# A change to a kernel

A Trainium2 kernel in raw Bass. Each change is traced through the code before it is run; then its result is given, and at the end why.

## The inputs

From the reference program:

~~~python
D_MODEL = 1024
BATCH = 1
SEQ = 1024
DEPTH = 1
DEC_BATCH = 1
DEC_SEQ = 32
PAST_LEN = 512
CHUNK = 64
N_META = 16
D_RG = 1024
N_RG_HEADS = 16
RG_HEAD_DIM = D_RG // N_RG_HEADS
RG_CONV = 4
RG_C = 8.0
D_CV = 1024
CV_CONV = 31
D_MIX = D_RG + D_CV
D_IN = 2 * D_RG + 3 * D_CV
EPS = 1e-6
kernel_name = 'hymba_rglru_conformer_stream_step'
_drawn_inputs = setup_inputs
def setup_inputs(seed: int = 0) -> dict:
    key = jax.random.key(seed)
    ks = jax.random.split(key, 24)
    f32 = jnp.float32
    nrm = lambda k, s, sc: jax.random.normal(k, s, f32) * sc
    u = jax.random.uniform(ks[12], (DEPTH, D_RG), f32, 0.9, 0.999)
    a0 = u ** (1.0 / RG_C)
    lam = jnp.log(a0) - jnp.log1p(-a0)
    return {
        'x_prompt': nrm(ks[0], (BATCH, SEQ, D_MODEL), 1.0),
        'x_sample': nrm(ks[1], (DEC_BATCH, DEC_SEQ, D_MODEL), 1.0),
        'state_rg_h': nrm(ks[2], (DEPTH, DEC_BATCH, D_RG), 0.5),
        'state_rg_conv': nrm(ks[3], (DEPTH, DEC_BATCH, RG_CONV - 1, D_RG), 1.0),
        'state_cv_conv': nrm(ks[4], (DEPTH, DEC_BATCH, CV_CONV - 1, D_CV), 0.5),
        'meta_tokens': nrm(ks[5], (N_META, D_MODEL), 1.0),
        'pre_norm_g': 1.0 + nrm(ks[6], (DEPTH, D_MODEL), 0.02),
        'w_in': nrm(ks[7], (DEPTH, D_MODEL, D_IN), D_MODEL ** -0.5),
        'rg_conv_w': nrm(ks[8], (DEPTH, RG_CONV, D_RG), RG_CONV ** -0.5),
        'rg_conv_b': nrm(ks[9], (DEPTH, D_RG), 0.02),
        'rg_wa': nrm(ks[10], (DEPTH, N_RG_HEADS, RG_HEAD_DIM, RG_HEAD_DIM), RG_HEAD_DIM ** -0.5),
        'rg_ba': nrm(ks[11], (DEPTH, D_RG), 0.02),
        'rg_wx': nrm(ks[13], (DEPTH, N_RG_HEADS, RG_HEAD_DIM, RG_HEAD_DIM), RG_HEAD_DIM ** -0.5),
        'rg_bx': nrm(ks[14], (DEPTH, D_RG), 0.02),
        'rg_lambda': lam,
        'cv_conv_w': nrm(ks[15], (DEPTH, CV_CONV, D_CV), CV_CONV ** -0.5),
        'cv_conv_b': nrm(ks[16], (DEPTH, D_CV), 0.02),
        'cv_ln_g': 1.0 + nrm(ks[17], (DEPTH, D_CV), 0.02),
        'cv_ln_b': nrm(ks[18], (DEPTH, D_CV), 0.02),
        'cv_w_pw2': nrm(ks[19], (DEPTH, D_CV, D_CV), D_CV ** -0.5),
        'cv_b_pw2': nrm(ks[20], (DEPTH, D_CV), 0.02),
        'w_out': nrm(ks[21], (DEPTH, D_MIX, D_MODEL), D_MIX ** -0.5),
        'post_norm_g': 1.0 + nrm(ks[22], (DEPTH, D_MODEL), 0.02),
    }
def setup_inputs(seed=0):
    import zlib
    import numpy as np
    out = dict(_drawn_inputs(seed))
    spreads = {}
    factors = {'rg_ba': 8.0,
     'rg_bx': 8.0,
     'cv_conv_b': 2.737,
     'cv_ln_g': 4.788,
     'cv_ln_b': 5.623,
     'cv_b_pw2': 3.459,
     'post_norm_g': 3.99}
    for name, (base, spread) in spreads.items():
        noise = np.random.default_rng([zlib.crc32(name.encode()), seed]).standard_normal(out[name].shape)
        drawn = base * np.exp(spread * noise) if base else spread * noise
        out[name] = __import__('jax').numpy.asarray(drawn.astype(out[name].dtype))
    for name, factor in factors.items():
        out[name] = (out[name] * factor).astype(out[name].dtype)
    return out
~~~

## The kernel

This version passes the check below. Parts that the changes do not touch are left out, as marked.

~~~python
from contextlib import ExitStack
import numpy as np
import concourse.bass as bass
from concourse import mybir
from concourse.alu_op_type import AluOpType as ALU
F32 = mybir.dt.float32
F32R = mybir.dt.float32r
ACT = mybir.ActivationFunctionType
P = 128
D = 1024
KT = D // P
META, SEQ, DEC = 16, 1024, 32
T = META + SEQ + DEC
TO = SEQ + DEC
# ... lines 15 to 17 left out
assert sum(n for _, n in XCH) == T and 3 * OCH == TO
# ... lines 19 to 22 left out
R_CH = R_LEN // 3
# ... lines 24 to 30 left out
C_LEN = SEQ + CPAD + DEC
C_SAMPLE = SEQ + CPAD
C_CH = C_LEN // 3
assert 3 * C_CH == C_LEN and META + C_LEN + CPAD == V_IN
P_CW, P_RW, P_RB, P_BA, P_BX, P_LAM, P_CB, P_LG, P_LB, P_B2, P_PG, P_H0, P_RS, P_CS = (
    0, 31, 35, 36, 37, 38, 39, 40, 41, 42, 43, 44, 45, 48)
PAR = P_CS + CPAD
Q_CW, Q_BA, Q_BX, Q_SP, Q_NSP = PAR, PAR + CW, PAR + CW + 1, PAR + CW + 2, PAR + CW + 3
PARQ = Q_NSP + 1
O_HP, O_HS, O_RP, O_RS, O_CP, O_CS = 0, 1, 2, 5, 8, 38
NOUT = O_CS + CPAD
# ... lines 42 to 49 left out
X_BANK = [0, 2, 4, 0, 2, 0, 2, 0, 2]
GAIN_BANK = 6
# ... lines 52 to 54 left out
MEAN_BANK, VAR_BANK = 5, 2
# ... lines 56 to 68 left out
LATE_PW, LATE_OUT = 0, KT
SQ_SLOT = [0, 1, 2, 3, 4, 1, 3, 1]
SQ_SUM = [0, 2, 4, 3]
HI_ACT, HI_DVE = [0, 1, 2, 4, 5, 7], [3, 6]
LO_POOL, LO_DVE = [1, 4, 6], [0, 2, 3, 5, 7]
DER_STEPS = 22
# ... lines 75 to 81 stand in the diff
          y_prompt, y_sample, rg_h_p, rg_c_p, cv_c_p, rg_h_s, rg_c_s, cv_c_s):
    top = [(nc.sbuf_base + 31) // 32 * 32]
    def take(nbytes):
        at = top[0]
        top[0] = at + (nbytes + 31) // 32 * 32
        assert top[0] <= nc.sbuf_usable_end, (top[0], nc.sbuf_usable_end)
        return at
    def at(name, shape, dt, offset):
        return nc.alloc_sbuf_tensor_at(name, [P] + shape, dt, offset=offset)
    def new(name, shape, dt=F32):
        return at(name, shape, dt, take(4 * int(np.prod(shape))))
    act_hi_at = top[0]
    act_hi = new("act_hi", [KT, T], F32R)
    act_lo = new("act_lo", [KT, T], F32R)
    conv_at = take(4 * KT * C_LEN)
    conv_out = at("conv_out", [KT, C_LEN], F32, conv_at)
    yc_lo = at("yc_lo", [KT, C_LEN], F32R, conv_at)
    wstage_at = take(2 * 4 * D)
    wstage = at("wstage", [2, KT, P], F32, wstage_at)
    w_hi = new("w_hi", [2, KT, P], F32R)
    w_lo = new("w_lo", [2, KT, P], F32R)
    w2_at = take(2 * 4 * D)
    w2_hi = at("w2_hi", [KT, P], F32R, w2_at)
    w2_lo = at("w2_lo", [KT, P], F32R, w2_at + 4 * D)
    par = new("par", [KT, PARQ])
    ident = new("ident", [P])
    mean_w = new("mean_w", [P])
    eps_col = new("eps_col", [1])
    WHI = [w_hi[:, 0], w_hi[:, 1], w2_hi[:, :, :]]
    WLO = [w_lo[:, 0], w_lo[:, 1], w2_lo[:, :, :]]
    arena = top[0]
    def phase(start):
        spot = [start]
        def put(name, shape, dt=F32):
# ... lines 116 to 118 left out
            return at(name, shape, dt, o)
# ... lines 120 to 132 left out
    rg_xl = at("rg_xl", [R_LEN], F32R, arena + 2 * 4 * R_LEN)
# ... lines 134 to 148 left out
    tanh_g = put("tanh_g", [T])
    cv_in = put("cv_in", [2, V_IN])
    csum = put("csum", [C_LEN])
    assert 4 * D <= 4 * R_LEN
    par_rows = at("par_rows", [D], F32, arena)
# ... lines 154 to 157 left out
    silu_l = at("silu_l", [2, TO], F32, cv_bufs)
    state_rows = at("state_rows", [D], F32, rstd_at)
    assert arena + 4 * KT * TO <= cv_bufs
    yr = at("yr", [KT, TO], F32, arena)
    yr_lo = at("yr_lo", [KT, TO], F32R, arena)
    put3, _ = phase(arena + 4 * KT * TO)
    o_tok = put3("o_tok", [9, D])
    rs_o = put3("rs_o", [2, 9])
    put4, spot = phase(w2_at)
    o_c = put4("o_c", [2, YCH[0][1]])
# ... lines 168 to 175 stand in the diff
    yr_spill = nc.dram_tensor("yr_spill", [KT, P, TO], F32, kind="Internal").ap()
    ctx = ExitStack()
    with ctx:
        def sem(name):
            return ctx.enter_context(nc.semaphore(name))
# ... lines 181 to 203 left out
        late_los = sem("late_los")
# ... lines 205 to 264 left out
        oproj = sem("oproj")
        half_done = sem("half_done")
        o_copied = sem("o_copied")
        o_sq = sem("o_sq")
        o_ssq = sem("o_ssq")
        ss_done = sem("ss_done")
        o_turned = sem("o_turned")
# ... lines 272 to 279 stand in the diff
        w_pw_v = cv_w_pw2.rearrange("d (k p) e -> p (d k) e", p=P)
        w_out_v = w_out.rearrange("d (h k p) e -> p (d h k) e", h=2, p=P)
        xp_v = x_prompt.rearrange("b t d -> (b t) d")
        xs_v = x_sample.rearrange("b t d -> (b t) d")
        first = P - META
        x_tiles = [[(0, meta_tokens, 0, META), (META, xp_v, 0, first)]]
        for t in range(1, 8):
            x_tiles.append([(0, xp_v, first + (t - 1) * P, P)])
        x_tiles.append([(0, xp_v, SEQ - META, META), (META, xs_v, 0, DEC)])
        x_rows = [P] * 8 + [META + DEC]
        NX = len(x_tiles)
        x_dmas = [len(t) for t in x_tiles]
# ... lines 292 to 299 stand in the diff
                   (P_RS, state_rg_conv[0, 0]), (P_CS, state_cv_conv[0, 0])]
        def hi_done(engine, k):
            if k in HI_DVE:
                engine.wait_ge(v_hi_dve, 2 * HI_DVE.index(k) + 2)
            else:
# ... lines 305 to 307 left out
        def _(sp):
            def load_x(t):
                for row, src, r0, n in x_tiles[t]:
                    if t >= 4:
                        sp.wait_ge(x_normed, t - 3)
                    sp.dma_start(x_in[row:row + n, t % 4, :], src[r0:r0 + n, :]).then_inc(x_loaded[t % 4], 16)
            def load_w(slot, src):
                sp.dma_start(wstage[:, slot], src).then_inc(w_loaded[slot], 16)
            def w_in_cols(s, c):
                return w_in_v[:, :, bass.ds(c * P + COLUMN[s] * D, P)]
# ... lines 318 to 336 left out
            def load_next(i, c0, k, cols):
# ... lines 338 to 340 left out
            def spill_silu(c):
                sp.wait_ge(gc_read, 2 * c + 2)
                after_reg_wait()
                sp.dma_start(silu_spill[bass.ds(c, 1)], silu_gc[:, :]).then_inc(sgc_out, 16)
            def spill_y(c):
                sp.wait_ge(y_done, 2 * c + 2)
                after_reg_wait()
                sp.dma_start(yr_spill[bass.ds(c, 1)], y_rg[:, :]).then_inc(yr_out, 16)
# ... lines 349 to 370 left out
            loop_loads(0, 6, last=True)
# ... lines 372 to 384 left out
            sp.wait_ge(late_los, LATE_PW + 1)
            load_w(0, w_pw_v[:, :, 2 * P:3 * P])
            sp.wait_ge(late_los, LATE_PW + 2)
            load_w(1, w_pw_v[:, :, 3 * P:4 * P])
            with sp.Fori(0, 2) as p:
                for h in range(2):
                    sp.wait_ge(yc, p * 2 + h + 1)
                    after_reg_wait()
                    sp.dma_start(silu_l[:, h], silu_spill[bass.ds(p * 2 + h + 2, 1)])\
                        .then_inc(silu_loaded[h], 16)
                    sp.wait_ge(late_los, p * 2 + LATE_PW + 3 + h)
                    after_reg_wait()
                    load_w(h, w_pw_v[:, :, bass.ds(p * (2 * P) + (h + 4) * P, P)])
# ... lines 398 to 400 left out
            sp.dma_start(yr[:, :, :], yr_spill.rearrange("k p t -> p k t")).then_inc(yr_in, 16)
            for h in range(2):
                sp.wait_ge(yc, 4 + h + 1)
                sp.dma_start(silu_l[:, h], silu_spill[6 + h]).then_inc(silu_loaded[h], 16)
                sp.wait_ge(late_los, LATE_PW + 7 + h)
                load_w(h, w_out_v[:, (1 - h) * KT:(2 - h) * KT, 0:P])
            with sp.Fori(1, KT) as e:
                for h in range(2):
# ... lines 409 to 432 stand in the diff
            pool.memset(ident[:, :], 0.0).then_inc(consts, 1)
            pool.memset(mean_w[:, :], 1.0 / D).then_inc(consts, 1)
            pool.memset(eps_col[:, :], EPS).then_inc(consts, 1)
            pool.memset(gate_h[:, :, :].bitcast(F32), 0.0).then_inc(consts, 1)
            pool.memset(gate_l[:, :, :].bitcast(F32), 0.0).then_inc(consts, 1)
# ... lines 438 to 440 left out
            TT = pool.tensor_tensor
            def take_wait():
                pool.sem_inc(pool_steps, 1)
            def w_lo_part(slot, stage, n):
                pool.wait_ge(w_his, n)
                TT(WLO[slot], wstage[:, stage], WHI[slot], ALU.subtract).then_inc(w_los, 1)
            def add_one(d):
                pool.wait_ge(g_read, 2 * d + 2)
                take_wait()
                pool.tensor_scalar(tanh_g[:, :], tanh_g[:, :], 1.0, None, ALU.add).then_inc(one_added, 1)
            def conv_input(d, b):
                pool.wait_ge(v_copied, 3 * d + 3)
                pool.wait_ge(one_added, d + 1)
                for lo, hi, src in ((CPAD, CPAD + META + SEQ, tanh_g[:, 0:META + SEQ]),
                                    (V_SAMPLE_IN, V_IN, tanh_g[:, META + SEQ:T])):
                    TT(cv_in[:, b, lo:hi], src, cv_in[:, b, lo:hi], ALU.mult).then_inc(glu_done, 1)
            def rg_low(c):
# ... lines 458 to 460 left out
                TT(rg_xl[:, :], rg_x[:, :], rg_xh[:, :], ALU.subtract).then_inc(rgxl, 1)
            def y_part(c, gr_reads=None):
                pool.wait_ge(h_done, 2 * c + 2)
                pool.wait_ge(gr_read, gr_reads or 2 * c + 2)
                TT(y_rg[:, 0:SEQ], rb[:, META:META + SEQ], y_rg[:, 0:SEQ], ALU.mult).then_inc(y_done, 1)
                TT(y_rg[:, SEQ:TO], rb[:, R_SAMPLE:R_SAMPLE + DEC], y_rg[:, SEQ:TO], ALU.mult)\
                    .then_inc(y_done, 1)
            def sum_channels(k):
# ... lines 469 to 472 left out
                TT(total, total, conv_out[:, bass.ds(k, 1), :], ALU.add).then_inc(csummed, 1)
            def lo_of(i, c0, k, slot):
                w_lo_part(slot, w_stage(c0, k), w_number(i, c0, k))
            def tile(i, c0, fst=False, last=False):
# ... lines 477 to 486 left out
                if not fst:
                    y_part(c - 1)
                    if isinstance(c, int) and c == 2:
                        pool.wait_ge(conv_done, 2)
                        TT(csum[:, :], conv_out[:, 0, :], conv_out[:, 1, :], ALU.add).then_inc(csummed, 1)
# ... lines 492 to 495 left out
            def load_par(rows):
                for row, src in rows:
                    pool.dma_start(par_rows[row:row + src.shape[0], :], src).then_inc(par_loaded, 16)
# ... lines 499 to 507 left out
            pool.memset(rg_in[:, R_SAMPLE_IN + DEC:R_IN + 1], 0.0).then_inc(pads, 1)
# ... lines 509 to 520 left out
            tile(0, 6, last=True)
# ... lines 522 to 525 left out
            def add_squares(n):
                a, b = SQ_SLOT[2 * n], SQ_SLOT[2 * n + 1]
                pool.wait_ge(squared, 2 * n + 2)
                TT(sqs[:, a, :], sqs[:, a, :], sqs[:, b, :], ALU.add).then_inc(sq_paired, 1)
            for n in range(3):
                add_squares(n)
            y_part(KT - 2)
            rg_low(KT - 1)
            pool.wait_ge(proj, 3 * N_IN)
            for k in LO_POOL:
                hi_done(pool, k)
                TT(act_lo[:, k, 0:SEQ], conv_out[:, k, 0:SEQ], act_hi[:, k, 0:SEQ],
                   ALU.subtract).then_inc(v_lo[0], 1)
                TT(act_lo[:, k, SEQ:TO], conv_out[:, k, C_SAMPLE:C_LEN], act_hi[:, k, SEQ:TO],
                   ALU.subtract).then_inc(v_lo[0], 1)
            y_part(KT - 1, 2 * KT + 1)
            pool.wait_ge(st_rows, 2)
            for dst, row, n in ((rg_h_p[0], O_HP, 1), (rg_h_s[0], O_HS, 1), (rg_c_p[0, 0], O_RP, RPAD),
                                (rg_c_s[0, 0], O_RS, RPAD), (cv_c_p[0, 0], O_CP, CPAD),
# ... lines 545 to 555 stand in the diff
                pe.matmul(out, wh, xh, start=start, stop=False)
                pe.matmul(out, wh, xl, start=False, stop=False)
                return pe.matmul(out, wl, xh, start=False, stop=stop)
            def chunk(s, j, bank=None, between={}):
                bank = BANK[s][j] if bank is None else bank
                c0, n = (META + j * OCH, OCH) if s in ("gr", "gc") else XCH[j]
                w = WSLOT[s]
                for k in range(KT):
                    mm = product(ps[:, bank, 0:n], WHI[w][:, k], WLO[w][:, k],
# ... lines 565 to 567 left out
                mm.then_inc(proj, 1)
            def turn_x(t):
                rows = x_rows[t]
# ... lines 571 to 573 left out
                elif t >= 3:
                    pe.wait_ge(x_lo, t - 2)
                for k in range(KT):
                    mm = pe.transpose(ps[:, X_BANK[t] + k // 4, k % 4 * P:k % 4 * P + rows],
                                      x_norm[0:rows, t % 2, k * P:(k + 1) * P], ident[0:rows, 0:rows])
                mm.then_inc(x_turned, 1)
            def gate_chunk(j, banks):
                for m, bank in enumerate(banks):
                    mm = product(ps[:, bank, 0:R_CH], gate_h[:, m], gate_l[:, m],
                                 rg_xh[:, j * R_CH:(j + 1) * R_CH], rg_xl[:, j * R_CH:(j + 1) * R_CH],
                                 True, True)
                    mm.then_inc(gates, 1)
# ... lines 586 to 650 left out
            for j in range(2):
                mm = pe.matmul(ps[:, GAIN_BANK + j, :], ones[0:1, :], g_row[0:1, j * 512:(j + 1) * 512],
# ... lines 653 to 662 left out
            for k in range(KT):
                mm = pe.transpose(ps[:, 7 * (k // 4), k % 4 * P:k % 4 * P + PAR],
# ... lines 665 to 691 left out
            for j in range(3):
                mm = pe.matmul(ps[:, MEAN_BANK + j, 0:C_CH], mean_w[:, :], csum[:, j * C_CH:(j + 1) * C_CH],
                               start=True, stop=True)
            mm.then_inc(mean_done, 1)
# ... lines 696 to 702 left out
            for n, slot in enumerate(SQ_SUM):
                pe.wait_ge(sq_paired, n + 1)
                for j in range(3):
                    mm = pe.matmul(ps[:, VAR_BANK + j, 0:C_CH], mean_w[:, :], sqs[:, slot, j * C_CH:(j + 1) * C_CH],
                                   start=(n == 0), stop=(n == len(SQ_SUM) - 1))
            mm.then_inc(sq_used, 1)
# ... lines 709 to 725 left out
            pe.wait_ge(late_los, LATE_PW + 2)
            pe.wait_ge(gc_read, 2 * KT)
            for k in range(KT):
# ... lines 729 to 732 left out
                for e in range(2):
                    if k == 0 and e == 1:
                        pe.wait_ge(gr_read, 2 * KT + 1)
                    for j in range(3):
                        mm = pw_product(e, k, j)
                    if k == KT - 1:
                        mm.then_inc(pw, 1)
# ... lines 740 to 742 left out
            for e in range(2, KT):
                if e == KT - 1:
# ... lines 745 to 748 left out
                    for k in range(KT):
                        mm = pe.transpose(ps[0:NOUT, k // 4, k % 4 * P:(k % 4 + 1) * P],
                                          states[:, k, :], ident[:, :])
                    mm.then_inc(st_turned, 1)
                pe.wait_ge(late_los, LATE_PW + e + 1)
                pe.wait_ge(yc, e - 1)
                for k in range(KT):
                    for j in range(3):
                        mm = pw_product(e, k, j)
                mm.then_inc(pw, 1)
            halves = [(act_hi, yc_lo), (act_lo, yr_lo)]
            def o_steps(h, k, j, start, stop, aside=False):
                hi, lo = halves[h]
                c0, n = YCH[j]
                return product(ps[:, j, 0:n], WHI[h][:, k], WLO[h][:, k],
                               y0_hi[:, c0:c0 + n] if aside else hi[:, k, c0:c0 + n],
                               lo[:, k, c0:c0 + n], start, stop)
            def turn_out(e, j, fst):
                pe.wait_ge(o_copied, e * 3 + j + 1)
                if not fst:
                    pe.wait_ge(o_placed, e * 3 + j - 2)
                for i, (c0, rows) in enumerate(out_tiles[j]):
# ... lines 771 to 785 stand in the diff
                        if h == 0:
                            pe.wait_ge(o_sq, e * 3 - 2 + j)
                        for k in range(KT):
# ... lines 789 to 802 stand in the diff
                pe.wait_ge(late_los, LATE_OUT + 1 + h)
                for k in range(KT):
                    pe.wait_ge(yl, h * KT + k + 1)
                    for j in range(3):
                        mm = o_steps(h, k, j, h == 0 and k == 0, h == 1 and k == KT - 1,
                                     aside=(h == 0 and k == 0))
                        if h == 1 and k == KT - 1:
                            mm.then_inc(oproj, 1)
                if h == 0:
                    mm.then_inc(half_done, 1)
# ... lines 813 to 824 stand in the diff
            def take_wait():
                act.sem_inc(act_steps, 1)
            def w_hi_part(slot, stage):
                A(WHI[slot], wstage[:, stage], ACT.Copy).then_inc(w_his, 1)
            act.preload_act_table(ACT.Sqrt)
            act.wait_ge(consts, 6)
            def x_stats(t):
                rows = x_rows[t]
# ... lines 833 to 835 left out
                A(sq_junk[0:rows, :], x_in[0:rows, t % 4, :], ACT.Square,
                  accum_out=sums[0:rows, t:t + 1]).then_inc(x_ss, 1)
                act.wait_ge(x_ss, t + 1)
                A(sums[0:rows, t:t + 1], sums[0:rows, t:t + 1], ACT.Sqrt, scale=1.0 / D,
                  bias=eps_col[0:rows, :]).then_inc(x_rt, 1)
            def x_hi_part(t):
                rows = x_rows[t]
                b = X_BANK[t]
                act.wait_ge(x_turned, t + 1)
                A(act_hi[:, :, t * P:t * P + rows].rearrange("p (b k) t -> p b k t", b=2),
                  ps[:, b:b + 2, :].rearrange("p b (k t) -> p b k t", t=P)[:, :, :, 0:rows],
                  ACT.Copy).then_inc(x_hi, 1)
# ... lines 848 to 862 left out
            for i in range(2):
                A(par[:, 4 * i:4 * i + 4, 0:PAR],
                  ps[:, 7 * i, :].rearrange("p (k n) -> p k n", n=P)[:, :, 0:PAR], ACT.Copy).then_inc(par_ready, 1)
            act.wait_ge(der, 2)
            A(small[:, 1, :], small[:, 1, :], ACT.Exp, scale=-1.0).then_inc(der_exp, 1)
            def gate_tanh(d):
# ... lines 869 to 874 left out
                A(tanh_g[:, 0:716].rearrange("p (j n) -> p j n", j=2), ps[:, bank:bank + 2, 0:358], ACT.Tanh,
                  scale=0.5).then_inc(g_read, 1)
                act.wait_ge(proj, n + 3)
                A(tanh_g[:, 716:T], ps[:, bank + 2, 0:356], ACT.Tanh, scale=0.5).then_inc(g_read, 1)
            def cv_setup(d, b, reuse):
# ... lines 880 to 883 left out
                A(par_cv[:, b:b + 1, :], par[:, bass.ds(d, 1), :], ACT.Copy).then_inc(par_cv_set, 1)
                A(cv_in[:, b:b + 1, CPAD + META + SEQ:V_SAMPLE_IN],
                  par[:, bass.ds(d, 1), P_CS:P_CS + CPAD], ACT.Copy, scale=2.0).then_inc(cv_state_set, 1)
            def copy_v(d, b):
# ... lines 888 to 891 left out
                A(cv_in[:, b, CPAD:CPAD + 716].rearrange("p (j n) -> p j n", j=2),
                  ps[:, banks[0]:banks[0] + 2, 0:358], ACT.Copy).then_inc(v_copied, 1)
                act.wait_ge(proj, n + 3)
                A(cv_in[:, b, CPAD + 716:CPAD + META + SEQ], ps[:, banks[2], 0:324], ACT.Copy).then_inc(v_copied, 1)
                A(cv_in[:, b, V_SAMPLE_IN:V_IN], ps[:, banks[2], 324:356], ACT.Copy).then_inc(v_copied, 1)
            def rg_setup(c, b, fst, reuse):
# ... lines 898 to 900 left out
                A(par_rg[:, b:b + 1, :], par[:, bass.ds(c, 1), :], ACT.Copy).then_inc(par_rg_set, 1)
# ... lines 902 to 917 left out
            def rg_input(c, b, n, fst, banks=BANK["x"]):
# ... lines 919 to 928 left out
                A(rg_x[:, :], rg_in[:, 0:R_LEN], ACT.Identity, scale=par_rg[:, b, P_RW:P_RW + 1],
                  bias=par_rg[:, b, P_RB:P_RB + 1]).then_inc(rtap0, 1)
# ... lines 931 to 937 left out
            def gates_chunk(c, b, j, banks):
                cols = slice(j * R_CH, (j + 1) * R_CH)
                for m, (bank, dst, bias) in enumerate(zip(banks, (ra, rd), (Q_BA, Q_BX))):
                    act.wait_ge(gates, 6 * c + 2 * j + m + 1)
                    A(dst[:, cols], ps[:, bank, 0:R_CH], ACT.Tanh, scale=0.5,
                      bias=par_rg[:, b, bias:bias + 1]).then_inc(gates_read, 1)
            def decay(c, b, fst):
# ... lines 945 to 948 left out
                A(rb[:, :], ra[:, :], ACT.Tanh, scale=par_rg[:, b, Q_SP:Q_SP + 1],
                  bias=par_rg[:, b, Q_SP:Q_SP + 1]).then_inc(th_done, 1)
                act.wait_ge(th_done, c + 1)
                A(ra[:, :], ra[:, :], ACT.Exp, scale=par_rg[:, b, Q_NSP:Q_NSP + 1],
                  bias=par_rg[:, b, Q_NSP:Q_NSP + 1]).then_inc(a_done, 1)
# ... lines 954 to 968 left out
            def tile(i, c0, fst=False, last=False):
# ... lines 970 to 975 left out
                else:
# ... lines 977 to 983 left out
                    A(tanh_g[:, 0:716].rearrange("p (j n) -> p j n", j=2), ps[:, 2:4, 0:358], ACT.Tanh,
                      scale=0.5).then_inc(g_read, 1)
# ... lines 986 to 1058 left out
            A(rstd_b[:, :].rearrange("p (j n) -> p j n", j=3), ps[:, VAR_BANK:VAR_BANK + 3, 0:C_CH], ACT.Ln,
              bias=eps_col[:, :]).then_inc(ln_rstd, 1)
# ... lines 1061 to 1075 left out
            for step, k in (("silu", 0), ("silu", 1), ("hi", 0), ("gr", 0), ("silu", 2), ("hi", 1), ("silu", 3),
                            ("gr", 1), ("hi", 2), ("silu", 4), ("gr", 2), ("silu", 5), ("hi", 4), ("silu", 6),
                            ("hi", 5), ("silu", 7), ("hi", 7)):
                if step == "silu":
                    act.wait_ge(z_done, k + 1)
                    A(conv_out[:, k, :], conv_out[:, k, :], ACT.Silu, scale=par[:, k, P_LG:P_LG + 1],
                      bias=par[:, k, P_LB:P_LB + 1]).then_inc(ln_silu, 1)
                elif step == "gr":
                    last_silu(k)
                else:
                    act.wait_ge(ln_silu, k + 1)
                    act.wait_ge(proj, 3 * N_IN)
                    A(act_hi[:, k, 0:SEQ], conv_out[:, k, 0:SEQ], ACT.Copy).then_inc(v_hi, 1)
                    A(act_hi[:, k, SEQ:TO], conv_out[:, k, C_SAMPLE:C_LEN], ACT.Copy).then_inc(v_hi, 1)
# ... lines 1090 to 1112 left out
            A(y0_hi[:, :], conv_out[:, 0, 0:TO], ACT.Copy).then_inc(yh, 1)
            act.wait_ge(pw, KT)
            for k in range(1, KT):
                act.wait_ge(yc, k + 1)
                A(act_hi[:, k, 0:TO], conv_out[:, k, 0:TO], ACT.Copy).then_inc(yh, 1)
# ... lines 1118 to 1121 left out
            A(act_hi[:, 0, 0:TO], y0_hi[:, :].bitcast(F32), ACT.Copy).then_inc(y0_placed, 1)
            act.wait_ge(yr_in, 16)
            for k in range(KT):
                A(act_lo[:, k, 0:TO], yr[:, k, :], ACT.Copy).then_inc(yh, 1)
            n_loads = [21 + KT // 2, 21 + KT // 2]
            def o_chunk(e, j, fst):
                c0, n = YCH[j]
                act.wait_ge(oproj, e * 3 + j + 1)
                if not (fst and j < 2):
                    act.wait_ge(o_turned, e * 3 + (0, -1, 1)[j])
                take_wait()
                A(o_c[:, j % 2:j % 2 + 1, 0:n], ps[:, j:j + 1, 0:n], ACT.Copy,
                  scale=par[:, bass.ds(e, 1), P_PG:P_PG + 1].rearrange("p a n -> p (a n)"))\
                    .then_inc(o_copied, 1)
                if not (fst and j == 0):
                    act.wait_ge(o_ssq, e * 3 + j)
                A(ps[:, 3, 0:n], ps[:, j, 0:n], ACT.Square).then_inc(o_sq, 1)
            def o_tile(e, fst):
                act.wait_ge(half_done, e + 1)
                act.wait_ge(w_loaded[0], e * 16 + 16 * (n_loads[0] + 1))
                w_hi_part(0, 0)
                for j in range(3):
                    o_chunk(e, j, fst)
                    if j == 1 and not fst:
                        act.wait_ge(oproj, e * 3 + 3)
                        act.wait_ge(w_loaded[1], e * 16 + 16 * (n_loads[1] + 1))
                        w_hi_part(1, 1)
                if fst:
                    act.wait_ge(w_loaded[1], 16 * (n_loads[1] + 1))
                    w_hi_part(1, 1)
            o_tile(0, True)
            with act.Fori(1, KT - 1) as e:
# ... lines 1154 to 1180 stand in the diff
            def w_lo_part(slot, stage, hi_count):
                dve.wait_ge(w_his, hi_count)
                TT(WLO[slot], wstage[:, stage], WHI[slot], ALU.subtract).then_inc(late_los, 1)
            def x_norm_part(t):
                rows = x_rows[t]
                dve.wait_ge(x_rt, t + 1)
                dve.reciprocal(sums[0:rows, t:t + 1], sums[0:rows, t:t + 1]).then_inc(x_rs, 1)
# ... lines 1188 to 1192 left out
                STT(out=x_norm[0:rows, t % 2, :], in0=x_in[0:rows, t % 4, :], scalar=sums[0:rows, t:t + 1],
                    in1=ps[0:rows, GAIN_BANK:GAIN_BANK + 2, :].rearrange("p b n -> p (b n)"), op0=ALU.mult,
                    op1=ALU.mult).then_inc(x_normed, 1)
            def x_lo_part(t):
                rows = x_rows[t]
                b = X_BANK[t]
                dve.wait_ge(x_hi, t + 1)
                src = ps[:, b:b + 2, :].rearrange("p b (k t) -> p (b k) t", t=P)[:, :, 0:rows]
                TT(act_lo[:, :, t * P:t * P + rows], src, act_hi[:, :, t * P:t * P + rows],
# ... lines 1202 to 1217 left out
            lam = par[:, :, P_LAM]
# ... lines 1219 to 1221 left out
            TT(z, lam, neg, ALU.max).then_inc(der, 1)
# ... lines 1223 to 1236 left out
            TS(par[:, :, Q_NSP], poly, -8.0, None, ALU.mult).then_inc(der, 1)
            TS(par[:, :, Q_CW:Q_CW + CW], par[:, :, P_CW:P_CW + CW], 0.5, None, ALU.mult).then_inc(der, 1)
            TS(par[:, :, Q_BA:Q_BA + 2], par[:, :, P_BA:P_BA + 2], 0.5, None, ALU.mult).then_inc(der, 1)
# ... lines 1240 to 1242 left out
            def tap(d, b, k):
                src, w = cv_in[:, b, META + k:META + k + C_LEN], par_cv[:, b, Q_CW + k:Q_CW + k + 1]
                if k > 0:
                    dve.wait_ge(taps, d * CPAD + k)
                if k == 0:
                    TS(acc, src, w, par_cv[:, b, P_CB:P_CB + 1], ALU.mult, ALU.add).then_inc(taps, 1)
                elif k < CPAD:
                    STT(out=acc, in0=src, scalar=w, in1=acc, op0=ALU.mult,
                        op1=ALU.add).then_inc(taps, 1)
                else:
                    STT(out=conv_out[:, bass.ds(d, 1), :].rearrange("p a n -> p (a n)"), in0=src, scalar=w,
                        in1=acc, op0=ALU.mult, op1=ALU.add).then_inc(conv_done, 1)
# ... lines 1255 to 1257 left out
            def conv_start(d, b, fst):
# ... lines 1259 to 1264 left out
                for o, i in ((O_CP, META + SEQ), (O_CS, V_IN - CPAD)):
                    TS(states[:, bass.ds(d, 1), o:o + CPAD], cv_in[:, b:b + 1, i:i + CPAD],
                       0.5, None, ALU.mult).then_inc(cv_saved, 1)
# ... lines 1268 to 1341 left out
            TT(csum[:, :], csum[:, :], conv_out[:, c, :], ALU.add).then_inc(csummed, 1)
# ... lines 1343 to 1345 left out
            for k in range(KT):
                t = conv_out[:, k, :].rearrange("p (j n) -> p j n", j=3)
                TT(t, t, ps[:, MEAN_BANK:MEAN_BANK + 3, 0:C_CH], ALU.subtract).then_inc(centred, 1)
# ... lines 1349 to 1351 left out
            TT(sqs[:, SQ_SLOT[6], :], sqs[:, SQ_SLOT[6], :], sqs[:, SQ_SLOT[7], :], ALU.add).then_inc(sq_paired, 1)
# ... lines 1353 to 1362 left out
            for step, k in (("z", 0), ("z", 1), ("z", 2), ("w", 1), ("z", 3), ("lo", 0), ("z", 4), ("z", 5),
                            ("lo", 2), ("hi", 3), ("lo", 3), ("z", 6), ("z", 7), ("hi", 6), ("lo", 5),
                            ("lo", 7)):
                if step == "z":
                    TT(conv_out[:, k, :], conv_out[:, k, :], rstd_b[:, :], ALU.mult).then_inc(z_done, 1)
                elif step == "w":
                    w_lo_part(1, 1, N_PW + 2)
                elif step == "hi":
                    dve.wait_ge(ln_silu, k + 1)
                    dve.wait_ge(proj, 3 * N_IN)
                    dve.tensor_copy(act_hi[:, k, 0:SEQ], conv_out[:, k, 0:SEQ]).then_inc(v_hi_dve, 1)
                    dve.tensor_copy(act_hi[:, k, SEQ:TO], conv_out[:, k, C_SAMPLE:C_LEN]).then_inc(v_hi_dve, 1)
                else:
                    hi_done(dve, k)
                    TT(act_lo[:, k, 0:SEQ], conv_out[:, k, 0:SEQ], act_hi[:, k, 0:SEQ],
                       ALU.subtract).then_inc(v_lo[1], 1)
                    TT(act_lo[:, k, SEQ:TO], conv_out[:, k, C_SAMPLE:C_LEN], act_hi[:, k, SEQ:TO],
                       ALU.subtract).then_inc(v_lo[1], 1)
            w_lo_part(2, 0, N_PW + 3)
            def pw_out(k):
# ... lines 1383 to 1385 left out
                STT(out=conv_out[:, k:k + 1, 0:TO].rearrange("p a (j n) -> p (a j) n", j=3),
                    in0=ps[:, PW_BANK[h]:PW_BANK[h] + 3, 0:OCH], scalar=par[:, k, P_B2:P_B2 + 1],
                    in1=silu_l[:, h].rearrange("p (j n) -> p j n", j=3), op0=ALU.add,
                    op1=ALU.mult).then_inc(yc, 1)
            def yc_low(k):
                dve.wait_ge(yh, k + 1)
                TT(yc_lo[:, k, 0:TO], conv_out[:, k, 0:TO], y0_hi[:, :] if k == 0 else act_hi[:, k, 0:TO],
# ... lines 1393 to 1411 left out
            w_lo_part(1, 1, N_OUT + 2)
            for k in range(4, KT):
                yc_low(k)
            for k in range(KT):
                dve.wait_ge(yh, KT + k + 1)
# ... lines 1417 to 1428 stand in the diff
                dve.wait_ge(o_sq, e * 3 + j + 1)
                if fst:
                    dve.tensor_copy(ssq[:, c0:c0 + n], ps[:, 3, 0:n]).then_inc(o_ssq, 1)
                else:
                    dve.wait_ge(o_ssq, e * 3 + j - 2)
                    TT(ssq[:, c0:c0 + n], ssq[:, c0:c0 + n], ps[:, 3, 0:n], ALU.add).then_inc(o_ssq, 1)
            w_lo_part(0, 0, N_OUT + 3)
            dve.wait_ge(st_out, 16 * 6)
            for j in range(3):
                add_squares(0, j, True)
            w_lo_part(1, 1, N_OUT + 4)
            for j in range(2):
                place(0, j)
            with dve.Fori(1, KT - 1) as e:
                place(e - 1, 2)
                w_lo_part(0, 0, e * 2 + N_OUT + 3)
                add_squares(e, 0, False)
                add_squares(e, 1, False)
                place(e, 0)
                w_lo_part(1, 1, e * 2 + N_OUT + 4)
                add_squares(e, 2, False)
# ... lines 1450 to 1482 stand in the diff
_OUTS = [(1, SEQ, D), (1, DEC, D), (1, 1, D), (1, 1, RPAD, D), (1, 1, CPAD, D),
         (1, 1, D), (1, 1, RPAD, D), (1, 1, CPAD, D)]
def kernel(**inputs):
    import concourse.bacc as bacc
    from concourse.bass_utils import run_bass_kernel_spmd
# ... lines 1488 to 1493 left out
    for i, shape in enumerate(_OUTS):
# ... lines 1495 to 1498 left out
~~~

## The check

Each version is built for the chip and then run in the instruction-level simulator with its race detector on. The run must end, and the outputs must be finite and agree with the reference within bounds. A version can fail by a data race, a semaphore race, a deadlock, NaN or inf, wrong values, a read of memory that it has not written, or a refusal by the build. The simulator fills memory that was never written with NaN and refuses most reads of bytes that still belong to an earlier tile. The race detector takes semaphore waits and drains, with what follows from them, as order. Queue order serves between TensorE's matmuls and transposes, except in the row-tile case below; on another engine it does not order a compute instruction's write after an earlier compute instruction's read, whatever the distance. It also counts as data races, when nothing orders them, two engines on one PSUM bank and 32-partition quadrant, reads included; two matmuls from different row tiles of one tiling mode into one bank and quadrant; and two Pool instructions in which different Q7 cores both read or both write the same 16 partitions, the cores being counted from each operand's start partition. A wait on an engine's compute instruction covers its earlier compute instructions. Most reads of SBUF or PSUM bytes last written under another tensor's name are refused, padding included.

## Change 1, to the kernel above

~~~diff
--- before.py
+++ after.py
@@ -75,7 +75,7 @@
 RTAPS_AT = [(0, 26), (1, 29), (3, 4), (4, 10), (5, 15), (6, 16), (7, 16)]
 IXQ_AT = [(1, 12), (2, 17), (3, 23), (4, 29), (6, 0), (7, 0), None]
 SCAN_AT = [(1, 17), (2, 22), (3, 28), (5, 3), (6, 0), (7, 0), None]
-YCH = [(0, 384), (384, 384), (768, 288)]
+YCH = [(640, 416), (256, 384), (0, 256)]
 def build(nc, x_prompt, x_sample, state_rg_h, state_rg_conv, state_cv_conv, meta_tokens, pre_norm_g,
           w_in, rg_conv_w, rg_conv_b, rg_wa, rg_ba, rg_wx, rg_bx, rg_lambda, cv_conv_w, cv_conv_b,
           cv_ln_g, cv_ln_b, cv_w_pw2, cv_b_pw2, w_out, post_norm_g,
@@ -168,8 +168,15 @@
     ssq = put4("ssq", [TO])
     assert spot[0] <= w2_at + 2 * 4 * D
     y0_hi = at("y0_hi", [TO], F32R, w2_at)
-    x_res0 = at("x_res0", [2, D], F32, wstage_at)
-    x_res2 = at("x_res2", [7, D], F32, act_hi_at)
+    def in_columns(buf, k):
+        return buf[:, k:k + 4, YCH[0][0]:YCH[0][0] + D // 4]
+    act_x = at("act_x", [2 * KT, T], F32, act_hi_at)
+    x_res = at("x_res", [4, D // 4], F32, wstage_at)
+    last_sq = at("last_sq", [YCH[0][1]], F32, wstage_at + 4 * D)
+    X_HOME = [x_res[:, :, :], in_columns(act_x, 0), in_columns(act_x, 4), in_columns(conv_out, 0),
+              in_columns(conv_out, 4), in_columns(act_x, 8), in_columns(act_x, 12), in_columns(yr, 0),
+              in_columns(yr, 4)]
+    X_AFTER = [0, 1, 1, 1, 1, 2, 2, 2, 2]
     ps = nc.alloc_psum_tensor("ps", [P, 8, 512], F32)
     acc = ps[:, ACC_BANK:8, :].rearrange("p b n -> p (b n)")[:, 0:C_LEN]
     silu_spill = nc.dram_tensor("silu_spill", [KT, P, TO], F32, kind="Internal").ap()
@@ -272,8 +279,9 @@
         o_placed = sem("o_placed")
         ss_root = sem("ss_root")
         ss_rs = sem("ss_rs")
-        o_scaled = sem("o_scaled")
-        y_ready = [sem("y_ready_dve"), sem("y_ready_pool")]
+        last_half = sem("last_half")
+        last_sqd = sem("last_sqd")
+        y_ready = sem("y_ready")
         xr_loaded = [sem(f"xr_loaded{j}") for j in range(3)]
         y_stored = sem("y_stored")
         w_in_v = w_in.rearrange("d (k p) e -> p (d k) e", p=P)
@@ -292,8 +300,9 @@
         assert first + 7 * P == SEQ - META
         def x_landed(t):
             return 16 * sum(x_dmas[u] for u in range(t % 4, t + 1, 4))
-        out_tiles = [[(0, P), (128, P), (256, P)], [(384, P), (512, P), (640, P)],
-                     [(768, P), (896, P), (1024, DEC)]]
+        out_tiles = [[(640, P), (768, P), (896, P), (SEQ, DEC)], [(256, P), (384, P), (512, P)],
+                     [(0, P), (128, P)]]
+        tile_base = [0, 4, 7]
         par_src = [(P_CW, cv_conv_w[0]), (P_RW, rg_conv_w[0]), (P_RB, rg_conv_b), (P_BA, rg_ba),
                    (P_BX, rg_bx), (P_LAM, rg_lambda), (P_CB, cv_conv_b), (P_LG, cv_ln_g),
                    (P_LB, cv_ln_b), (P_B2, cv_b_pw2), (P_PG, post_norm_g), (P_H0, state_rg_h[0]),
@@ -409,24 +418,30 @@
                     sp.wait_ge(late_los, LATE_OUT + 2 * e - 1 + h)
                     after_reg_wait()
                     load_w(h, w_out_v[:, (1 - h) * KT:(2 - h) * KT, bass.ds(e * P, P)])
-            flat = [t for j in out_tiles for t in j]
             sp.wait_ge(late_los, LATE_OUT + 2 * KT)
-            for n in range(2):
-                c0, rows = flat[n]
-                sp.dma_start(x_res0[0:rows, n], xp_v[c0:c0 + rows, :]).then_inc(xr_loaded[0], 16)
-            sp.wait_ge(half_done, KT)
-            for n in range(2, 9):
-                c0, rows = flat[n]
-                src, r0 = (xp_v, c0) if c0 < SEQ else (xs_v, 0)
-                sp.dma_start(x_res2[0:rows, n - 2], src[r0:r0 + rows, :]).then_inc(xr_loaded[n // 3], 16)
-            for n, (c0, rows) in enumerate(flat):
-                dst, r0 = (y_prompt[0], c0) if c0 < SEQ else (y_sample[0], 0)
-                if n % 3 < 2:
-                    sp.wait_ge(y_ready[0], n // 3 * 2 + n % 3 + 1)
-                else:
-                    sp.wait_ge(y_ready[1], n // 3 + 1)
-                sp.dma_start(dst[r0:r0 + rows, :], o_tok[0:rows, n]).then_inc(y_stored, 16)
-            sp.wait_ge(y_stored, 16 * len(flat))
+            for j, tiles in enumerate(out_tiles):
+                for i, (c0, rows) in enumerate(tiles):
+                    n = tile_base[j] + i
+                    src, r0 = (xp_v, c0) if c0 < SEQ else (xs_v, 0)
+                    if X_AFTER[n] == 1:
+                        sp.wait_ge(last_half, 1)
+                    elif X_AFTER[n] == 2:
+                        sp.wait_ge(oproj, 3 * (KT - 1) + 1)
+                    sp.dma_start(X_HOME[n][0:rows], src[r0:r0 + rows, :].rearrange("t (a n) -> t a n", a=4))\
+                        .then_inc(xr_loaded[j], 16)
+            for j, tiles in enumerate(out_tiles):
+                for i, (c0, rows) in enumerate(tiles):
+                    n = tile_base[j] + i
+                    dst, r0 = (y_prompt[0], c0) if c0 < SEQ else (y_sample[0], 0)
+                    if j < 2:
+                        sp.wait_ge(y_ready, n + 1)
+                        sp.dma_start(dst[r0:r0 + rows, :], o_tok[0:rows, n]).then_inc(y_stored, 16)
+                    else:
+                        for h in range(2):
+                            cols = slice(h * (D // 2), (h + 1) * (D // 2))
+                            sp.wait_ge(y_ready, tile_base[2] + 2 * i + h + 1)
+                            sp.dma_start(dst[r0:r0 + rows, cols], o_tok[0:rows, n, cols]).then_inc(y_stored, 16)
+            sp.wait_ge(y_stored, 16 * (tile_base[2] + 4))
         @block.gpsimd
         def _(pool):
             pool.memset(ones[0:1, :], 1.0).then_inc(ones_set, 1)
@@ -545,11 +560,6 @@
                                 (cv_c_s[0, 0], O_CS, CPAD)):
                 pool.dma_start(dst, state_rows[row:row + n, :]).then_inc(st_out, 16)
             pool.wait_ge(st_out, 16 * 6)
-            for j in range(3):
-                n, rows = 3 * j + 2, out_tiles[j][2][1]
-                pool.wait_ge(xr_loaded[j], 16 * 3)
-                pool.wait_ge(o_scaled, j + 1)
-                TT(o_tok[0:rows, n], o_tok[0:rows, n], x_res2[0:rows, n - 2], ALU.add).then_inc(y_ready[1], 1)
         @block.tensor
         def _(pe):
             def product(out, wh, wl, xh, xl, start, stop):
@@ -771,15 +781,20 @@
                     mm = pe.transpose(ps[0:rows, 4 + j, i * P:(i + 1) * P],
                                       o_c[:, j % 2, i * P:i * P + rows], ident[:, :])
                 mm.then_inc(o_turned, 1)
-            def token_sums(j):
-                pe.wait_ge(o_ssq, 3 * (KT - 1) + j + 1)
+            def earlier_sums(j):
+                pe.wait_ge(o_ssq, 3 * (KT - 2) + j + 1)
                 if j > 0:
-                    pe.wait_ge(ss_root, 3 * j)
+                    pe.wait_ge(ss_root, tile_base[j])
                 for i, (c0, rows) in enumerate(out_tiles[j]):
-                    mm = pe.matmul(ps[0:rows, 7, i:i + 1], ssq[:, c0:c0 + rows], mean_w[:, 0:1],
-                                   start=(i == 0), stop=True, skip_group_check=True)
+                    pe.matmul(ps[0:rows, 7, i:i + 1], ssq[:, c0:c0 + rows], mean_w[:, 0:1],
+                              start=(i == 0), stop=False, skip_group_check=True)
+            def last_sums(j):
+                pe.wait_ge(last_sqd, j + 1)
+                for i, (c0, rows) in enumerate(out_tiles[j]):
+                    mm = pe.matmul(ps[0:rows, 7, i:i + 1], last_sq[:, i * P:i * P + rows], mean_w[:, 0:1],
+                                   start=False, stop=True, skip_group_check=True)
                 mm.then_inc(ss_done, 1)
-            def o_tile(e, first, last):
+            def o_tile(e, first):
                 for h in range(2):
                     pe.wait_ge(late_los, e * 2 + LATE_OUT + 1 + h)
                     for j in range(3):
@@ -789,14 +804,32 @@
                             mm = o_steps(h, k, j, h == 0 and k == 0, h == 1 and k == KT - 1)
                             if h == 1 and j > 0 and k == 2:
                                 turn_out(e, j - 1, False)
-                            if h == 1 and j > 0 and k == 3 and last:
-                                token_sums(j - 1)
                         if h == 0 and j == 2:
                             mm.then_inc(half_done, 1)
                         if h == 0 and j == 0:
                             turn_out(e - 1, 2, first)
                         if h == 1:
                             mm.then_inc(oproj, 1)
+            def last_o_tile():
+                e = KT - 1
+                for j in range(3):
+                    pe.wait_ge(o_sq, e * 3 - 2 + j)
+                    for h in range(2):
+                        if j == 0:
+                            pe.wait_ge(late_los, e * 2 + LATE_OUT + 1 + h)
+                        for k in range(KT):
+                            mm = o_steps(h, k, j, h == 0 and k == 0, h == 1 and k == KT - 1)
+                            if h == 0 and j > 0 and k == 2:
+                                last_sums(j - 1)
+                                turn_out(e, j - 1, False)
+                            if h == 1 and k == 5:
+                                earlier_sums(j)
+                        if h == 0 and j == 0:
+                            mm.then_inc(last_half, 1)
+                            turn_out(e - 1, 2, False)
+                    mm.then_inc(oproj, 1)
+                last_sums(2)
+                turn_out(e, 2, False)
             pe.wait_ge(yc, KT)
             pe.wait_ge(st_rows, 2)
             for h in range(2):
@@ -813,12 +846,10 @@
             for j in range(2):
                 turn_out(0, j, True)
             pe.wait_ge(y0_placed, 1)
-            o_tile(1, True, False)
+            o_tile(1, True)
             with pe.Fori(2, KT - 1) as e:
-                o_tile(e, False, False)
-            o_tile(KT - 1, False, True)
-            turn_out(KT - 1, 2, False)
-            token_sums(2)
+                o_tile(e, False)
+            last_o_tile()
         @block.scalar
         def _(act):
             A = act.activation
@@ -1154,27 +1185,32 @@
                 o_tile(e, False)
             e = KT - 1
             act.preload_act_table(ACT.Sqrt)
+            def last_squares(j):
+                n = YCH[j][1]
+                act.wait_ge(oproj, 3 * e + j + 1)
+                if j > 0:
+                    act.wait_ge(ss_done, j)
+                A(last_sq[:, 0:n], ps[:, j, 0:n], ACT.Square).then_inc(last_sqd, 1)
+            def last_copy(j):
+                n = YCH[j][1]
+                act.wait_ge(o_turned, e * 3 + (0, -1, 1)[j])
+                A(o_c[:, j % 2, 0:n], ps[:, j, 0:n], ACT.Copy, scale=par[:, e, P_PG:P_PG + 1])\
+                    .then_inc(o_copied, 1)
             def roots(j):
                 act.wait_ge(ss_done, j + 1)
-                for i, (c0, rows) in enumerate(out_tiles[j]):
-                    n = 3 * j + i
-                    A(rs_o[0:rows, 0, n:n + 1], ps[0:rows, 7, i:i + 1], ACT.Sqrt,
-                      bias=eps_col[0:rows, :]).then_inc(ss_root, 1)
-            def scaled(j):
-                n, rows = 3 * j + 2, out_tiles[j][2][1]
-                act.wait_ge(o_placed, 3 * e + j + 1)
-                act.wait_ge(ss_rs, n + 1)
-                A(o_tok[0:rows, n], o_tok[0:rows, n], ACT.Copy, scale=rs_o[0:rows, 1, n:n + 1])\
-                    .then_inc(o_scaled, 1)
-            o_chunk(e, 0, False)
+                n, whole = tile_base[j], sum(rows == P for c0, rows in out_tiles[j])
+                A(rs_o[:, 0, n:n + whole], ps[:, 7, 0:whole], ACT.Sqrt, bias=eps_col[:, :]).then_inc(ss_root, whole)
+                if j == 0:
+                    A(rs_o[0:DEC, 0, 3:4], ps[0:DEC, 7, 3:4], ACT.Sqrt, bias=eps_col[0:DEC, :]).then_inc(ss_root, 1)
+            last_squares(0)
+            last_copy(0)
             roots(0)
-            o_chunk(e, 1, False)
-            scaled(0)
+            last_squares(1)
+            last_copy(1)
             roots(1)
-            o_chunk(e, 2, False)
-            scaled(1)
+            last_squares(2)
+            last_copy(2)
             roots(2)
-            scaled(2)
         @block.vector
         def _(dve):
             STT, TT, TS = dve.scalar_tensor_tensor, dve.tensor_tensor, dve.tensor_scalar
@@ -1417,12 +1453,10 @@
                 TT(yr_lo[:, k, :], yr[:, k, :], act_lo[:, k, 0:TO], ALU.subtract).then_inc(yl, 1)
             def place(e, j):
                 dve.wait_ge(o_turned, e * 3 + j + 1)
-                n = len(out_tiles[j])
-                if j == 2:
-                    n -= 1
-                    dve.tensor_copy(o_tok[0:DEC, 8:9, bass.ds(e * P, P)],
-                                    ps[0:DEC, 6:7, n * P:(n + 1) * P])
-                dve.tensor_copy(o_tok[:, 3 * j:3 * j + n, bass.ds(e * P, P)],
+                n = 3 if j < 2 else 2
+                if j == 0:
+                    dve.tensor_copy(o_tok[0:DEC, 3:4, bass.ds(e * P, P)], ps[0:DEC, 4:5, n * P:(n + 1) * P])
+                dve.tensor_copy(o_tok[:, tile_base[j]:tile_base[j] + n, bass.ds(e * P, P)],
                                 ps[:, 4 + j, 0:n * P].rearrange("p (a n) -> p a n", n=P)).then_inc(o_placed, 1)
             def add_squares(e, j, fst):
                 c0, n = YCH[j]
@@ -1450,33 +1484,30 @@
                 place(e, 1)
             e = KT - 1
             def rstd(j):
-                for i, (c0, rows) in enumerate(out_tiles[j]):
-                    n = 3 * j + i
-                    dve.wait_ge(ss_root, n + 1)
-                    dve.reciprocal(rs_o[0:rows, 1, n:n + 1], rs_o[0:rows, 0, n:n + 1]).then_inc(ss_rs, 1)
-            def y_tile(n):
-                dve.wait_ge(o_placed, 3 * e + n // 3 + 1)
-                dve.wait_ge(xr_loaded[n // 3], 16 * 3)
-                dve.wait_ge(ss_rs, n + 1)
-                x = x_res0[:, n] if n < 2 else x_res2[:, n - 2]
-                STT(out=o_tok[:, n], in0=o_tok[:, n], scalar=rs_o[:, 1, n:n + 1], in1=x,
-                    op0=ALU.mult, op1=ALU.add).then_inc(y_ready[0], 1)
+                n, whole = tile_base[j], sum(rows == P for c0, rows in out_tiles[j])
+                dve.wait_ge(ss_root, n + len(out_tiles[j]))
+                dve.reciprocal(rs_o[:, 1, n:n + whole], rs_o[:, 0, n:n + whole]).then_inc(ss_rs, 1)
+                if j == 0:
+                    dve.reciprocal(rs_o[0:DEC, 1, 3:4], rs_o[0:DEC, 0, 3:4]).then_inc(ss_rs, 1)
+            def y_part(j, i, a0, a1):
+                n, rows = tile_base[j] + i, out_tiles[j][i][1]
+                dve.wait_ge(o_placed, 3 * e + j + 1)
+                dve.wait_ge(xr_loaded[j], 16 * len(out_tiles[j]))
+                dve.wait_ge(ss_rs, j + 2)
+                o = o_tok[0:rows, n].rearrange("p (a n) -> p a n", a=4)[:, a0:a1]
+                STT(out=o, in0=o, scalar=rs_o[0:rows, 1, n:n + 1], in1=X_HOME[n][0:rows, a0:a1],
+                    op0=ALU.mult, op1=ALU.add).then_inc(y_ready, 1)
             place(e - 1, 2)
-            add_squares(e, 0, False)
-            place(e, 0)
-            rstd(0)
-            y_tile(0)
-            add_squares(e, 1, False)
-            place(e, 1)
-            y_tile(1)
-            rstd(1)
-            y_tile(3)
-            add_squares(e, 2, False)
+            for j in range(2):
+                place(e, j)
+                rstd(j)
+                for i in range(len(out_tiles[j])):
+                    y_part(j, i, 0, 4)
             place(e, 2)
-            y_tile(4)
             rstd(2)
-            y_tile(6)
-            y_tile(7)
+            for i in range(2):
+                for a in (0, 2):
+                    y_part(2, i, a, a + 2)
 _INS = ["x_prompt", "x_sample", "state_rg_h", "state_rg_conv", "state_cv_conv", "meta_tokens", "pre_norm_g",
         "w_in", "rg_conv_w", "rg_conv_b", "rg_wa", "rg_ba", "rg_wx", "rg_bx", "rg_lambda", "cv_conv_w",
         "cv_conv_b", "cv_ln_g", "cv_ln_b", "cv_w_pw2", "cv_b_pw2", "w_out", "post_norm_g"]
~~~

### Trace

1. The hunks, in the diff's order.
- `YCH` becomes (640,416), (256,384), (0,256). It touches `o_c` width, PSUM banks 0-3 and the `ssq` columns.
- `x_res0`/`x_res2` give way to `act_x`, `x_res`, `last_sq`, `X_HOME`, `X_AFTER`.
- Semaphores: `o_scaled` leaves, `last_half` and `last_sqd` arrive, `y_ready` becomes one.
- `out_tiles` is regrouped 4/3/2, with `tile_base` [0,4,7].
- SP: residual loads and output stores are rewritten.
- Pool: its three tail adds go.
- PE: `token_sums` splits into `earlier_sums` and `last_sums`; the last tile becomes `last_o_tile`, j outermost.
- ACT: `last_squares`, `last_copy`, merged `roots`.
- DVE: `place`, `rstd`, `y_part` and the tail order.

2. Chunks. 640+416=1056=`TO`, 256+384=640, 0+256=256, so `TO` is covered once. Each n is at most 512, one bank. `o_c` takes 2·416·4=3328 bytes and `ssq` 4224, in all 7552, inside the asserted 8192. `turn_out` for j=0 writes bank 4 at i·128, the fourth block being 384:512 on 32 rows, read from `o_c[:, 0, 384:416]`. That fits.

3. Does the wider `o_c` trample `y0_hi`, which shares `w2_at`? The first write of `o_c` waits `oproj` 1. PE reaches that after `yl`, DVE made `yl` after `yh` KT+k+1, and ACT issued those after `y0_placed`. The aside products precede it in TensorE order too. Ordered.

4. Residual homes. `act_hi` is 8·1072·4=34304 bytes, a multiple of 32, so `act_x` rows 0-7 lie exactly on `act_hi` and 8-15 on `act_lo`. `conv_out` and `yc_lo` share stride `C_LEN`; `yr` and `yr_lo` share `TO`. Each of homes 1-8 is columns 640:896, which only chunk j=0 reads. Homes 1-4 are `act_hi` and `yc_lo`, operands of h=0. SP waits `last_half` 1, put on the last product of h=0, j=0. Homes 5-8 are `act_lo` and `yr_lo`, operands of h=1, and wait `oproj` 22, on the last product of h=1, j=0. Later chunks read columns below 640 only. The DMA writes and the DVE reads go through the same `X_HOME` name, so no foreign-name read occurs.

5. `x_res` is 4096 bytes, wstage slot 0; `last_sq` starts at +4096 with 1664 bytes, in slot 1. SP waits `late_los` 8+16=24, which follows the last low part and hence `w_his` and `w_loaded`. ACT writes `last_sq` with no `late_los` wait of its own. Is that ordered? It waits `oproj` 22, and PE waited `e * 2 + LATE_OUT + 1 + h` = 23 and 24 at j=0 before it. The slot-1 reads have ended.

6. PE last tile, e=7. The bank waits are `o_sq` 19, 20, 21; ACT's squares of e=6 give exactly those. `half_done` now receives seven increments, and ACT's last need is e=6, value 7. Both weight slots stay loaded over all three j, and nothing reloads them.
- j=0: h=0, `last_half`, then `turn_out(6,2)` with `o_copied` 21 and `o_placed` 18. In h=1, k=5, `earlier_sums(0)` waits `o_ssq` 19, which DVE made in its loop.
- j=1: at h=0, k=2, `last_sums(0)` waits `last_sqd` 1; ACT makes it after `oproj` 22, already given. Then `turn_out(7,0)` has `o_copied` 22 and `o_placed` 19. `earlier_sums(1)` waits `ss_root` 4.
- j=2: `last_sums(1)`, `turn_out(7,1)` with `o_copied` 23 and `o_placed` 20; `earlier_sums(2)` waits `ss_root` 7. After the loop come `last_sums(2)` and `turn_out(7,2)` with `o_placed` 21, from DVE's first tail `place`.

7. Can ACT close a cycle with this? `last_copy(0)` waits `o_turned` 21, the turn inside j=0; `last_copy(1)` waits 20; `last_copy(2)` waits 22, given in j=1. `roots(0)` waits `ss_done` 1, and PE needs only `last_sqd` 1, already issued by ACT. `last_squares(1)` waits `oproj` 23, which needs `ss_root` 4 from `roots(0)`, earlier on ACT. j=2 repeats this with `ss_root` 7 from `roots(1)`. No cycle appears. `last_sq` reuse is held by `ss_done` j.

8. Bank 7 accumulation. `start=(i == 0)` clears the bits of the bank on all four quadrants, since the first tile has 128 rows. Columns 1-3 find clear bits and overwrite, then `last_sums` with `start=False` adds. This is the idiom of the Trainium skill's "PSUM — Partial Sum Buffer": disjoint columns, one first flag per bank. The interleaved main group lies in bank j, so its bits are untouched. The next start in bank 7 waits for the ACT reads through `ss_root`. Values: e=0..6 come from `ssq`, e=7 from `last_sq`, both unscaled squares, each multiplied by 1/D.

9. `roots` reads `ps[:, 7, 0:whole]`, three columns of 128 written rows, then 32 rows of column 3. Does `.then_inc(ss_root, whole)` hold, with whole=3? Counts go 3, 4, 7, 9, and DVE waits 0+4, 4+3, 7+2, so they agree. On legality, the overview of the Trainium skill says compute semaphores increment by 1. No printed line puts a larger step on a compute instruction. The printed code shows no refusal of one, and this remains the one open point of build legality.

10. DVE tail. `ss_rs` gets 2, then 1, then 1; `y_part` waits j+2 = 2, 3, 4. `xr_loaded[j]` waits 64, 48, 32 for 4, 3, 2 DMAs, always the full total. `place` fills `o_tok` 0-2 and row 3 for 32 partitions, then 4-6, then 7-8; the increment on the second copy covers the first. `y_part` waits `o_placed` 22, 23, 24 before reading. Its operands are [rows,4,256] on both sides, [rows,2,256] for j=2, all starting at partition 0, with exact in-place output.

11. Does dropping the last `add_squares` strand anyone? `o_ssq` ends at 21, PE's highest wait is 18+3=21, and ACT's tail no longer writes bank 3. The removed `scaled` and Pool add take the `o_scaled` increment and wait with them.

12. Stores. SP waits `y_ready` 1-7 for tiles 0-6, then 8-11 for the four halves of tiles 7 and 8; DVE gives 4+3+4=11. The halves 0:512 and 512:1024 match a=0:2 and 2:4. `y_stored` waits 16·11, and 7+4=11. Row offsets: tile 3 has c0=1024, so it goes to `xs_v` and `y_sample` at row 0.

13. Weighing. Space, counts, bank order, accumulation bits and residual homes all close. The riskiest new access is the DMA into live columns of `act_hi` and `yc_lo`, closed by `mm.then_inc(last_half, 1)` after the only chunk that reads 640:896. The residual risk is the increment of 3 on an activation, which could bring a refusal. The forecast is a pass.

Verdict before the run: it passes the check (chance of passing: 84 in 100).

### Result

The version passed the check.

## Why change 1 passed

A near version failed with a data race:

~~~text
PsumBankConflict: PSUM bank conflict (core 0): DVE READ(ps) and the earlier Activation READ(ps) both use PSUM bank 2, partitions 0-31, and nothing orders them: the earlier instruction is Activation instruction #433 and engine DVE is only synchronized with Activation instructions through #432.
Prior Instruction I-4476 : ACT Activation wait:S[ss_done]>=2 out=[dt.float32@last_sq_102_set:[[416, 128], [1, 256]]] in=[dt.float32@ps_set+1024:[[4096, 128], [1, 256]], 0, 1, 0] func=ActivationFunctionType.Square  update:S[last_sqd]++1
[cut]
~~~

From that version to this one:

~~~diff
--- before.py
+++ after.py
@@ -1194,5 +1194,5 @@
             def last_copy(j):
                 n = YCH[j][1]
-                act.wait_ge(o_turned, e * 3 + (0, -1)[j])
+                act.wait_ge(o_turned, e * 3 + (0, -1, 1)[j])
                 A(o_c[:, j % 2, 0:n], ps[:, j, 0:n], ACT.Copy, scale=par[:, e, P_PG:P_PG + 1])\
                     .then_inc(o_copied, 1)
@@ -1210,4 +1210,5 @@
             roots(1)
             last_squares(2)
+            last_copy(2)
             roots(2)
         @block.vector
@@ -1503,8 +1504,4 @@
                 for i in range(len(out_tiles[j])):
                     y_part(j, i, 0, 4)
-            dve.wait_ge(oproj, 3 * e + 3)
-            dve.wait_ge(o_turned, 3 * e + 1)
-            TS(o_c[:, 0, 0:YCH[2][1]], ps[:, 2, 0:YCH[2][1]], par[:, e, P_PG:P_PG + 1], None, ALU.mult)\
-                .then_inc(o_copied, 1)
             place(e, 2)
             rstd(2)
~~~

In the tail, each of banks 0, 1 and 2 is read twice: once for the squares, once for the scaled copy. This version keeps both reads on one engine. `last_squares(2)` and `last_copy(2)` are both ScalarE instructions, and `act.wait_ge(oproj, 3 * e + j + 1)` puts them after the last product in bank 2.

The near version had no `last_copy(2)`. VectorE did that copy with `TS(o_c[:, 0, 0:YCH[2][1]], ps[:, 2, 0:YCH[2][1]], ...)`, after waiting only `oproj` 24 and `o_turned` 22. Neither wait covers `last_squares(2)`. The message names that instruction: I-4476, a `Square` of 256 columns at `ps_set+1024` (bank 2, since 2·512 = 1024), waiting `ss_done` 2 and incrementing `last_sqd`. VectorE was ordered only through Activation instruction #432, and this one is #433. The VectorE instruction is cut from the message; that `TS` is the only VectorE instruction in the near version's tail that reads bank 2, since `place` reads banks 4 to 6.

The deciding rule is that two engines may not be on one PSUM bank and quadrant unordered, reads included. It stands in the message and the stated check. The Trainium skill's page "PSUM — Partial Sum Buffer" measures a ScalarE read against a VectorE read raising the collision on 20 of 20 executes.

The third entry in `(0, -1, 1)[j]` makes `last_copy(2)` wait `o_turned` 22, the turn that last read `o_c[:, 0]`.

The trace in hindsight. The forecast was right. Steps 6 and 7 decide it: their waits recount correctly (`o_copied` 21 to 23, `o_placed` 18 to 21, `o_turned` 21, 20, 22), and step 7 places the copies and the squares on ACT. No step, however, asks which engines read banks 0 to 2 in the tail, the place where the near version broke. Step 13 names the residual DMA as the riskiest access instead; its closing through `last_half` holds in the code. The result settles step 9's open doubt for the build and the simulator: the increment by `whole` is accepted. Behaviour on a chip was not run. Step 5's total of 24 for `late_los` leans on low parts in left-out lines, which the change does not touch.

To carry over. When a change moves one of two reads of a PSUM bank to another engine, check for a wait between the two readers; a wait on the matmul that filled the bank does not order them against each other.
